# FFN Strassen stage: on-chip operand sums, slot-backed weight staging, a late residual add and a new prefetch policy

A Trainium2 kernel in Tile, reviewed for correctness before it was run.

## The reference

~~~python
import jax
import jax.numpy as jnp
from jax import lax
import numpy as np
D_MODEL = 2048
BATCH = 1
SEQ = 512
DEPTH = 1
A_HEADS = 8
A_KV_HEADS = 2
A_HEAD_DIM = 128
IDX_HEADS = 16
IDX_DIM = 64
TOPK_MAX = 256
M_HEADS = 8
M_Q_LORA = 512
M_KV_LORA = 256
M_NOPE = 128
M_ROPE = 64
M_V = 128
D_FF = 5632
CONV_W = 3
ROPE_THETA = 500000.0
ROT_FRACTION = 4
EPS = 1e-6
Q_BLOCK = 128
N_ADA = 6
IN_SIZES = (A_HEADS * A_HEAD_DIM, A_KV_HEADS * A_HEAD_DIM, A_KV_HEADS * A_HEAD_DIM,
            IDX_HEADS * IDX_DIM, IDX_DIM, IDX_HEADS,
            M_Q_LORA, M_KV_LORA, M_ROPE,
            D_MODEL, D_MODEL)
IN_DIM = sum(IN_SIZES)
IDX_W_SCALE = (IDX_HEADS * IDX_DIM) ** -0.5
kernel_name = 'hybrid_dsa_mla_convffn_adaln'
def rms_norm(t, g):
    tf = t.astype(jnp.float32)
    y = tf * lax.rsqrt(jnp.mean(tf * tf, axis=-1, keepdims=True) + EPS)
    return (y * g.astype(jnp.float32)).astype(t.dtype)
def rope_tables(pos, rot_dim):
    inv = ROPE_THETA ** (-jnp.arange(0, rot_dim, 2, dtype=jnp.float32) / rot_dim)
    ang = pos[..., None] * inv
    return jnp.cos(ang)[:, :, None, :], jnp.sin(ang)[:, :, None, :]
def apply_rope(t, cos, sin):
    r = cos.shape[-1] * 2
    tf = t[..., :r].astype(jnp.float32)
    t1, t2 = tf[..., : r // 2], tf[..., r // 2:]
    rot = jnp.concatenate([t1 * cos - t2 * sin, t2 * cos + t1 * sin], axis=-1).astype(t.dtype)
    return jnp.concatenate([rot, t[..., r:]], axis=-1)
def split_cols(t, sizes):
    offsets = np.cumsum(sizes)[:-1]
    return jnp.split(t, [int(o) for o in offsets], axis=-1)
def to_blocks(t, nb):
    b = t.shape[0]
    return jnp.moveaxis(t.reshape((b, nb, Q_BLOCK) + t.shape[2:]), 1, 0)
def from_blocks(t):
    nb, b, tq = t.shape[:3]
    return jnp.moveaxis(t, 0, 1).reshape((b, nb * tq) + t.shape[3:])
def dsa_attention(q, k, v, qi, ki, wi):
    B, S, H, dh = q.shape
    G = k.shape[2]
    n_sel = min(TOPK_MAX, S // 4)
    nb = S // Q_BLOCK
    key_pos = jnp.arange(S)
    scale = dh ** -0.5
    def block(args):
        q_b, qi_b, wi_b, start = args
        q_pos = start + jnp.arange(Q_BLOCK)
        causal = key_pos[None, :] <= q_pos[:, None]
        dots = jnp.einsum('bthd,bsd->bths', qi_b, ki, preferred_element_type=jnp.float32)
        score = jnp.einsum('bths,bth->bts', jax.nn.relu(dots), wi_b.astype(jnp.float32))
        score = jnp.where(causal[None], score, -jnp.inf)
        _, sel = lax.top_k(score, n_sel)
        valid = sel <= q_pos[None, :, None]
        k_sel = jax.vmap(lambda kk, ii: kk[ii])(k, sel)
        v_sel = jax.vmap(lambda vv, ii: vv[ii])(v, sel)
        qg = q_b.reshape(B, Q_BLOCK, G, H // G, dh)
        logits = jnp.einsum('btgrd,btkgd->btgrk', qg, k_sel,
                            preferred_element_type=jnp.float32) * scale
        logits = jnp.where(valid[:, :, None, None, :], logits, -jnp.inf)
        p = jax.nn.softmax(logits, axis=-1).astype(v.dtype)
        o = jnp.einsum('btgrk,btkgd->btgrd', p, v_sel)
        return o.reshape(B, Q_BLOCK, H * dh)
    starts = jnp.arange(nb) * Q_BLOCK
    out = lax.map(block, (to_blocks(q, nb), to_blocks(qi, nb), to_blocks(wi, nb), starts))
    return from_blocks(out)
def causal_dense_attention(q, k, v):
    B, S, H, dqk = q.shape
    dv = v.shape[-1]
    nb = S // Q_BLOCK
    key_pos = jnp.arange(S)
    scale = dqk ** -0.5
    def block(args):
        q_b, start = args
        q_pos = start + jnp.arange(Q_BLOCK)
        causal = key_pos[None, :] <= q_pos[:, None]
        logits = jnp.einsum('bthd,bshd->bhts', q_b, k, preferred_element_type=jnp.float32) * scale
        logits = jnp.where(causal[None, None], logits, -jnp.inf)
        p = jax.nn.softmax(logits, axis=-1).astype(v.dtype)
        return jnp.einsum('bhts,bshd->bthd', p, v).reshape(B, Q_BLOCK, H * dv)
    starts = jnp.arange(nb) * Q_BLOCK
    out = lax.map(block, (to_blocks(q, nb), starts))
    return from_blocks(out)
def parallel_mixers(h, w_in, g_qa, g_ka, g_mq_lat, w_mq_up, g_mkv_lat, w_mkv_up,
                    g_qm, g_km, w_pa, w_pb, w_o, rope_a, rope_i, rope_m):
    B, S, _ = h.shape
    proj = h @ w_in
    (qa, ka, va, qi, ki, wi, mq_lat, mkv_lat, mk_rope, gate_a, gate_b) = split_cols(proj, IN_SIZES)
    qa = apply_rope(rms_norm(qa.reshape(B, S, A_HEADS, A_HEAD_DIM), g_qa), *rope_a)
    ka = apply_rope(rms_norm(ka.reshape(B, S, A_KV_HEADS, A_HEAD_DIM), g_ka), *rope_a)
    va = va.reshape(B, S, A_KV_HEADS, A_HEAD_DIM)
    qi = apply_rope(qi.reshape(B, S, IDX_HEADS, IDX_DIM), *rope_i)
    ki = apply_rope(ki[:, :, None, :], *rope_i)[:, :, 0, :]
    o_a = dsa_attention(qa, ka, va, qi, ki, wi * IDX_W_SCALE)
    mq = (rms_norm(mq_lat, g_mq_lat) @ w_mq_up).reshape(B, S, M_HEADS, M_NOPE + M_ROPE)
    mkv = (rms_norm(mkv_lat, g_mkv_lat) @ w_mkv_up).reshape(B, S, M_HEADS, M_NOPE + M_V)
    mk_nope, mv = mkv[..., :M_NOPE], mkv[..., M_NOPE:]
    mk_r = jnp.broadcast_to(mk_rope[:, :, None, :], (B, S, M_HEADS, M_ROPE))
    mk = rms_norm(jnp.concatenate([mk_nope, mk_r], axis=-1), g_km)
    mq = rms_norm(mq, g_qm)
    mq = jnp.concatenate([mq[..., :M_NOPE], apply_rope(mq[..., M_NOPE:], *rope_m)], axis=-1)
    mk = jnp.concatenate([mk[..., :M_NOPE], apply_rope(mk[..., M_NOPE:], *rope_m)], axis=-1)
    o_b = causal_dense_attention(mq, mk, mv)
    merged = jax.nn.sigmoid(gate_a) * (o_a @ w_pa) + jax.nn.sigmoid(gate_b) * (o_b @ w_pb)
    return merged @ w_o
def conv_ffn(h, w_up, w_conv, b_conv, w_down):
    S = h.shape[1]
    u = h @ w_up
    up = jnp.pad(u, ((0, 0), (CONV_W - 1, 0), (0, 0)))
    conv = b_conv
    for j in range(CONV_W):
        conv = conv + w_conv[j] * up[:, j:j + S]
    gate, val = jnp.split(conv, 2, axis=-1)
    return (jax.nn.silu(gate) * val) @ w_down
def setup_inputs(seed: int = 0) -> dict:
    key = jax.random.key(seed)
    ks = jax.random.split(key, 24)
    f32 = jnp.float32
    def nrm(k, shape, scale):
        return jax.random.normal(k, shape, f32) * scale
    def gain(k, shape):
        return 1.0 + 0.02 * jax.random.normal(k, shape, f32)
    L, D = DEPTH, D_MODEL
    x = nrm(ks[0], (BATCH, SEQ, D), 1.0)
    c = nrm(ks[1], (BATCH, D), 1.0)
    offset = jax.random.randint(ks[2], (BATCH, 1), 0, 1024, dtype=jnp.int32)
    positions = (jnp.arange(SEQ, dtype=jnp.int32)[None, :] + offset).astype(jnp.int32)
    return {
        'x': x,
        'c': c,
        'positions': positions,
        'g_attn': gain(ks[3], (L, D)),
        'g_ffn': gain(ks[4], (L, D)),
        'w_ada': nrm(ks[5], (L, D, N_ADA * D), 0.5 * D ** -0.5),
        'b_ada': nrm(ks[6], (L, N_ADA * D), 0.01),
        'w_in': nrm(ks[7], (L, D, IN_DIM), D ** -0.5),
        'g_qa': gain(ks[8], (L, A_HEAD_DIM)),
        'g_ka': gain(ks[9], (L, A_HEAD_DIM)),
        'g_mq_lat': gain(ks[10], (L, M_Q_LORA)),
        'w_mq_up': nrm(ks[11], (L, M_Q_LORA, M_HEADS * (M_NOPE + M_ROPE)), M_Q_LORA ** -0.5),
        'g_mkv_lat': gain(ks[12], (L, M_KV_LORA)),
        'w_mkv_up': nrm(ks[13], (L, M_KV_LORA, M_HEADS * (M_NOPE + M_V)), M_KV_LORA ** -0.5),
        'g_qm': gain(ks[14], (L, M_NOPE + M_ROPE)),
        'g_km': gain(ks[15], (L, M_NOPE + M_ROPE)),
        'w_pa': nrm(ks[16], (L, A_HEADS * A_HEAD_DIM, D), (A_HEADS * A_HEAD_DIM) ** -0.5),
        'w_pb': nrm(ks[17], (L, M_HEADS * M_V, D), (M_HEADS * M_V) ** -0.5),
        'w_o': nrm(ks[18], (L, D, D), D ** -0.5),
        'w_up': nrm(ks[19], (L, D, 2 * D_FF), D ** -0.5),
        'w_conv': nrm(ks[20], (L, CONV_W, 2 * D_FF), CONV_W ** -0.5),
        'b_conv': nrm(ks[21], (L, 2 * D_FF), 0.01),
        'w_down': nrm(ks[22], (L, D_FF, D), D_FF ** -0.5),
    }
def reference(x, c, positions, g_attn, g_ffn, w_ada, b_ada, w_in, g_qa, g_ka,
              g_mq_lat, w_mq_up, g_mkv_lat, w_mkv_up, g_qm, g_km, w_pa, w_pb, w_o,
              w_up, w_conv, b_conv, w_down):
    pos = positions.astype(jnp.float32)
    rope_a = rope_tables(pos, A_HEAD_DIM // ROT_FRACTION)
    rope_i = rope_tables(pos, IDX_DIM // ROT_FRACTION)
    rope_m = rope_tables(pos, M_ROPE)
    c_act = jax.nn.silu(c)
    for l in range(DEPTH):
        mod = (c_act @ w_ada[l] + b_ada[l])[:, None, :]
        sh_a, sc_a, gt_a, sh_f, sc_f, gt_f = jnp.split(mod, N_ADA, axis=-1)
        h = rms_norm(x, g_attn[l]) * (1.0 + sc_a) + sh_a
        y = parallel_mixers(h, w_in[l], g_qa[l], g_ka[l], g_mq_lat[l], w_mq_up[l],
                            g_mkv_lat[l], w_mkv_up[l], g_qm[l], g_km[l], w_pa[l], w_pb[l],
                            w_o[l], rope_a, rope_i, rope_m)
        x = x + gt_a * y
        h = rms_norm(x, g_ffn[l]) * (1.0 + sc_f) + sh_f
        x = x + gt_f * conv_ffn(h, w_up[l], w_conv[l], b_conv[l], w_down[l])
    return x
_drawn_inputs = setup_inputs
def setup_inputs(seed=0):
    import zlib
    import numpy as np
    out = dict(_drawn_inputs(seed))
    spreads = {}
    factors = {'g_attn': 8.0,
     'g_ffn': 8.0,
     'b_ada': 6.117,
     'g_qa': 8.0,
     'g_ka': 8.0,
     'g_mq_lat': 8.0,
     'w_mq_up': 2.819,
     'g_mkv_lat': 8.0,
     'g_qm': 8.0,
     'g_km': 8.0,
     'b_conv': 33.7}
    for name, (base, spread) in spreads.items():
        noise = np.random.default_rng([zlib.crc32(name.encode()), seed]).standard_normal(out[name].shape)
        drawn = base * np.exp(spread * noise) if base else spread * noise
        out[name] = jnp.asarray(drawn.astype(out[name].dtype))
    for name, factor in factors.items():
        out[name] = (out[name] * factor).astype(out[name].dtype)
    return out
~~~

## The kernel before

This version passed the check below.

Parts that the change does not touch are left out, as marked.

~~~python
import math
from collections import deque
from contextlib import ExitStack, nullcontext
import concourse.bass as bass
import concourse.tile as tile
from concourse import mybir
from concourse.masks import make_identity
from concourse._compat import with_exitstack
F32 = mybir.dt.float32
F32R = mybir.dt.float32r
BF = mybir.dt.bfloat16
I32 = mybir.dt.int32
AF = mybir.ActivationFunctionType
ALU = mybir.AluOpType
AX = mybir.AxisListType
P = 128
T = 512
D = 2048
KD = D // P
EPS = 1e-6
NEG = -1e30
THETA = 500000.0
C_QA, C_KA, C_QI, C_KI = 0, 1024, 1536, 2560
C_MQ, C_MKV, C_GA, C_GB = 2640, 3152, 3472, 5520
DFF = 5632
@with_exitstack
def trunk_layer_kernel(
# ... lines 28 to 33 left out
    PRI=4000,
    GP=3,
    U1=4,
    U2=10,
    PLAN="A0 A1|A2 A3|B0 B1 B2 B3|A4 A5 A6 A7|B4 B5 B6 B7|A8 A9 A10 A11|B8 B9 B10 B11|A12 A13 A14 A15 B12 B13 B14 B15",
    TS=0.36,
    TP=1.25,
    TB=1.25,
    TO=1.25,
    HG=2,
    AFT=(-1,),
    PEU=((2, 5, 8, 11, 14),) * 2 + ((),) * 6,
    DH=(6, 6, 5, 5),
):
    nc = tc.nc
    V, A, G, PE, SP = nc.vector, nc.scalar, nc.gpsimd, nc.tensor, nc.sync
    pool = ctx.enter_context(tc.tile_pool(name="main", bufs=1))
    sm = ctx.enter_context(tc.tile_pool(name="small", bufs=6))
    psum = ctx.enter_context(tc.tile_pool(name="psum", bufs=1, space=bass.MemoryType.PSUM))
    dram = ctx.enter_context(tc.tile_pool(name="scratch", bufs=1, space=bass.MemoryType.DRAM))
# ... lines 54 to 56 left out
    def get(dt=F32):
        i = free.popleft()
        if cur[i] is None or cur[i].dtype != dt:
            cur[i] = pool.tile([P, T], dt, name=f"slot{i}", tag=f"slot{i}")
# ... lines 61 to 67 left out
    bank = [psum.tile([P, T], F32, name=f"bank{i}") for i in range(8)]
    NR, NH = 5, 3
    WB = 1104
    raw_b = [pool.tile([P, WB], F32, name=f"raw{i}") for i in range(NR)]
    hi_b = [pool.tile([P, WB], F32R, name=f"whi{i}") for i in range(NH)]
    lo_b = [pool.tile([P, WB], F32R, name=f"wlo{i}") for i in range(NH)]
# ... lines 74 to 77 left out
    def wtile(src, k0, kg, c0, n, pri=PRI, more=None):
# ... lines 79 to 95 left out
        return (hi.rearrange("p (k n) -> p k n", k=kg), lo.rearrange("p (k n) -> p k n", k=kg))
    def split(dst_hi, dst_lo, src):
        A.activation(dst_hi, src, AF.Copy)
        V.tensor_tensor(dst_lo, src, r32(dst_hi), ALU.subtract)
    def mm3(o, lh, ll, rh, rl, first, last):
        PE.matmul(o, lh, rh, start=first, stop=False)
        PE.matmul(o, lh, rl, start=False, stop=False)
# ... lines 103 to 137 left out
    ident = pool.tile([P, P], F32, name="ident")
    make_identity(nc, ident)
    ones = pool.tile([P, 1], F32, name="ones")
    V.memset(ones, 1.0)
    ones_r = pool.tile([P, P], F32R, name="ones_r")
    A.activation(ones_r, ones.to_broadcast([P, P]), AF.Copy)
    mhalf = pool.tile([P, 4], F32, name="mhalf")
# ... lines 145 to 178 left out
    col1 = pool.tile([P, P], F32, name="col1")
    col2 = pool.tile([P, 26], F32, name="col2")
    c_act = pool.tile([P, KD], F32, name="c_act")
# ... lines 182 to 184 left out
    Z = zslot[:, 0:256].bitcast(BF)
# ... lines 186 to 188 left out
    def rsqrt_mean(dst, ss, n, w):
        v = sm.tile([P, w], F32, name="rsm")
        V.tensor_scalar(v, ss, 1.0 / n, EPS, op0=ALU.mult, op1=ALU.add)
        G.tensor_tensor(dst, v, mhalf[:, :w], ALU.pow)
    ssx = pool.tile([P, 16], F32, name="ssx")
    rstd = pool.tile([P, 4], F32, name="rstd")
    junk = get()
    for tb in range(4):
        for q in range(4):
            A.activation(junk, xs[tb][q], AF.Square, accum_out=ssx[:, tb * 4 + q:tb * 4 + q + 1])
        ssr = sm.tile([P, 1], F32, name="ss1")
# ... lines 200 to 232 left out
    mod = pool.tile([P, 96], F32, name="mod")
    s_a = pool.tile([P, KD], F32, name="s_a")
    s_f = pool.tile([P, KD], F32, name="s_f")
# ... lines 236 to 270 left out
    def quarter_k(j, w):
# ... lines 272 to 278 left out
        seg = seg0[0]
        def fin(i, b, r=P):
            if last:
                t = part[name][i][0:r]
# ... lines 283 to 358 left out
    wcv = pool.tile([P, 4, 88], F32, name="wcv")
# ... lines 360 to 366 left out
    pos_c = pool.tile([P, 4], F32, name="pos_c")
    V.tensor_copy(pos_c, bank[7][:, 256:260])
    NF = 56
# ... lines 370 to 380 left out
    MAGIC = 12582912.0
    TWO_PI = 2.0 * math.pi
# ... lines 383 to 389 left out
    PIC = 3.1415925
# ... lines 391 to 421 left out
    def rope(t3, H, rot, name, tb):
        h = rot // 2
        tmp = sm.tile([P, 2, H, rot], F32, name="ropetmp", bufs=2)
# ... lines 425 to 431 left out
    AT = bank[4:8]
    MM = bank[0:4]
# ... lines 434 to 439 left out
    wi = pool.tile([P, 4, 16], F32, name="wi")
# ... lines 441 to 459 left out
    for tb in range(1, 4):
        S = (tb + 1) * P
# ... lines 462 to 489 left out
        m8 = sm.tile([P, 8], F32, name="m8")
# ... lines 491 to 499 left out
        cgt = sm.tile([P, 1], F32, name="cgt")
# ... lines 501 to 520 left out
    nsc_a = pool.tile([P, 4, 8], F32, name="nsc_a")
# ... lines 522 to 524 left out
    for tb in range(4):
        t = kva[tb]
        k3 = t[:, 0:256].rearrange("p (n d) -> p n d", n=2)
        ss = sm.tile([P, 2], F32, name="ss2")
        head_ss(ss, k3, tb)
        r = sm.tile([P, 2], F32, name="rs2")
# ... lines 531 to 533 left out
    for g in range(2):
        b = at_bank()
        for tb in range(4):
            PE.transpose(b[:, tb * P:(tb + 1) * P], kva[tb][:, g * P:(g + 1) * P], ident)
        A.activation(kaT[g], b, AF.Copy, scale=gk_col)
    def ev_qa(cb):
        def ev(tb, b):
            t = get()
            A.activation(t, b, AF.Copy)
            q3 = t.rearrange("p (n d) -> p n d", n=4)
            ss = sm.tile([P, 4], F32, name="ss4")
            head_ss(ss, q3, tb)
            n = nsc_a[:, tb, cb * 4:cb * 4 + 4]
            r = sm.tile([P, 4], F32, name="rs4")
# ... lines 548 to 553 left out
            o = get()
            A.activation(o, bb, AF.Copy, scale=gq_col)
            put(t)
            qaT[tb, cb] = o
# ... lines 558 to 574 left out
    def attend_p(qk, maskf, nsc, vf, dh, dl):
# ... lines 576 to 578 left out
        for qb in (3, 2, 1, 0):
            S = (qb + 1) * P
# ... lines 581 to 583 left out
            mn = sm.tile([P, 1], F32, name="mn")
            su = sm.tile([P, 1], F32, name="su")
            ri = sm.tile([P, 1], F32, name="ri")
            V.tensor_tensor_reduce(p, b[:, :S], maskf(qb), nsc(qb), 3e38, ALU.add, ALU.min, mn)
            A.activation(p, p, AF.Exp, bias=mn, scale=-1.0, accum_out=su)
            V.reciprocal(ri, su)
            V.tensor_scalar(p, p, ri, None, op0=ALU.mult)
        return i, pq, pt, vf, dh, dl
    def attend_pv(i, pq, pt, vf, dh, dl):
        for kc in range(4):
# ... lines 594 to 600 left out
            else:
                A.activation(d, b[:, :n], AF.Copy)
        ob = at_bank()
        for kc in range(4):
            PE.matmul(ob[:, kc * P:], vf(kc), pt[3 - kc], start=kc == 0, stop=kc == 3)
        oh, ol = att["o"][2 * i], att["o"][2 * i + 1]
        A.activation(oh, ob, AF.Copy)
        V.tensor_tensor(ol, ob, r32(oh), ALU.subtract)
        if dh is not None:
            G.dma_start(dh, oh)
            G.dma_start(dl, ol)
    oa_d = [(dram.tile([P, T], F32R, name=f"oah{i}"), dram.tile([P, T], F32R, name=f"oal{i}")) for i in range(8)]
    ob_d = [(dram.tile([P, T], F32R, name=f"obh{i}"), dram.tile([P, T], F32R, name=f"obl{i}")) for i in range(6)]
    ada_blocks = [8, 9, 10, 11, 16, 17, 18, 19, 12, 13, 14, 15, 20, 21, 22, 23]
    gst = [get(), get()]
    ada_acc = [get(), get(), get()]
    ada_in_slots = [False]
    def ada_stream():
        for n, cb in enumerate(ada_blocks):
            assert len(pend) < 3
            acc = ada_acc[n % 3]
            for kp in range(8):
                if ada_in_slots[0]:
                    ts = [get(), get()]
                    for i in range(2):
                        k = kp * 2 + i
                        SP.dma_start(ts[i], w_ada[k * P:(k + 1) * P, cb * 512:(cb + 1) * 512])
                else:
                    raw = rawq.popleft()
                    t = raw[:, 0:1024].rearrange("p (k n) -> p k n", k=2)
                    SP.dma_start(t, w_ada[kp * 2 * P:(kp + 1) * 2 * P, cb * 512:(cb + 1) * 512]
                                 .rearrange("(k p) n -> p k n", p=P))
                    ts = [t[:, 0], t[:, 1]]
# ... lines 634 to 642 left out
                else:
                    rawq.append(raw)
                yield None
            pend.append((cb, acc))
            done[0] += 1
    pend = []
    done = [0]
    stream = ada_stream()
    credit = [0.0]
    age = [0]
    def ticker(rate, fb=None):
        def tick():
            credit[0] += rate
            while credit[0] >= 1.0:
                credit[0] -= 1.0
                next(stream, None)
                age[0] = age[0] + 1 if pend else 0
                if fb and age[0] > 3:
                    flush_cols(fb())
        return tick
    gtr_d = {cb: dram.tile([P, T], F32, name=f"gtr{cb}") for cb in (8, 9, 10, 11)}
    def flush_cols(b):
        while pend:
            cb, acc = pend.pop(0)
            hi, lo = getr(), getr()
            split(hi, lo, acc)
            PE.matmul(b, ones_r, hi, start=True, stop=False)
            PE.matmul(b, ones_r, lo, start=False, stop=True)
            put(hi, lo)
            if cb in gtr_d:
                A.activation(acc, b, AF.Copy)
                G.dma_start(gtr_d[cb], acc)
            else:
# ... lines 676 to 678 left out
                s4 = sm.tile([P, 4], F32, name="ss4")
                V.tensor_reduce(s4, a3, axis=AX.X, op=ALU.add)
                mod_cols(mod[:, cb * 4:cb * 4 + 4], s4, col1[:, cb * 4:cb * 4 + 4])
    def gate_row(t, cb):
        G.dma_start(t, gtr_d[cb])
        G.dma_start(t, b_ada[0:1, cb * 512:(cb + 1) * 512].to_broadcast([P, T]), accum_op=ALU.add)
    def reload(d):
        pairs = []
        for dh, dl in d:
            th, tl = getr(), getr()
            G.dma_start(th, dh)
            G.dma_start(tl, dl)
            pairs.append((th, tl))
        return pairs
    gate_d = [dram.tile([P, T], F32, name=f"gate{k}") for k in range(2 * KD)]
    for m in range(3):
        G.dma_start(gate_d[m], part["B"][4 + m])
        put(part["B"][4 + m])
    def ev_store(dst, j0):
        def ev(m, b):
# ... lines 699 to 701 left out
            else:
                A.activation(t, b, AF.Copy)
            G.dma_start(dst[j0 + m], t)
        return ev
    krot = pool.tile([P, 4, 64], F32, name="krot")
    ss_kr = pool.tile([P, 4], F32, name="ss_kr")
    kvT = [(getr(), getr()) for _ in range(2)]
    gmq, gmkv = col2[:, 16:20], col2[:, 20:22]
    def lat_rows(t, n, i):
        ss = sm.tile([P, 1], F32, name="ss1")
        A.activation(sq[i % 2][:, :n], t[:, :n], AF.Square, accum_out=ss)
        r = sm.tile([P, 1], F32, name="rs1")
        rsqrt_mean(r, ss, n, 1)
        V.tensor_scalar(t[:, :n], t[:, :n], r, None, op0=ALU.mult)
    def lat_T(ts, dst, gcol, k0=0):
        for k, (hi, lo) in enumerate(dst, k0):
            b = at_bank()
            for tb in range(4):
                PE.transpose(b[:, tb * P:(tb + 1) * P], ts[tb][:, k * P:(k + 1) * P], ident)
            A.activation(hi, b, AF.Copy, scale=gcol[:, k:k + 1])
            V.scalar_tensor_tensor(lo, b, gcol[:, k:k + 1], r32(hi), op0=ALU.mult, op1=ALU.subtract)
    ml = [get() for _ in range(4)]
    def ev_mkv(tb, b):
        t = ml[tb]
        A.activation(t[:, :320], b, AF.Copy)
        lat_rows(t, 256, tb)
        A.activation(sq[tb % 2][:, 0:64], t[:, 256:320], AF.Square, accum_out=ss_kr[:, tb:tb + 1])
# ... lines 729 to 734 left out
    def ev_mq(tb, b):
        A.activation(ml2[tb], b, AF.Copy)
        lat_rows(ml2[tb], 512, tb)
    lin_tm(w_in, C_MQ, 512, h, KD, MM, ev_mq)
    mq_d = [(dram.tile([P, T], F32R, name=f"mqh{i}"), dram.tile([P, T], F32R, name=f"mql{i}")) for i in range(4)]
    for k, (dh, dl) in enumerate(mq_d):
        hi, lo = getr(), getr()
        lat_T(ml2, [(hi, lo)], gmq, k)
# ... lines 743 to 761 left out
    for hd in range(9):
        if hd < 8:
            g = hd // 4
            def qk(o, qb, S, hd=hd, g=g):
                PE.matmul(o[:, :S], qaT[qb, g][:, (hd % 4) * P:(hd % 4 + 1) * P], kaT[g][:, :S], start=True, stop=True)
            state = attend_p(qk, lambda qb: mask[qb], lambda qb, hd=hd: nsc_a[:, qb, hd:hd + 1],
                             lambda kc, g=g: kva[kc][:, 256 + g * P:256 + (g + 1) * P], *oa_d[hd])
        fill(1, 1)
        if prev:
# ... lines 771 to 780 left out
    HT = T // 2
    KH = KD // 2
    WN = KH * P
    def sums(ts, n):
        return [tuple(x[:, (k % 2) * HT:(k % 2 + 1) * HT] for x in ts[n][k // 2]) for k in range(KH)]
    def quarter(act, k0, c0):
        return [(act[k0 + k][0][:, c0:c0 + HT], act[k0 + k][1][:, c0:c0 + HT]) for k in range(KH)]
    def operands(act, ts):
        return (quarter(act, 0, 0), quarter(act, KH, 0), quarter(act, KH, HT)) + tuple(sums(ts, n) for n in range(4))
    def sum_tiles(raw, ts):
        for n in range(4):
            hi, lo = getr(), getr()
            split(hi, lo, raw[n])
            ts[n].append((hi, lo))
            put(raw[n])
    class Pair:
        def __init__(self, rs, load, fin, K=KH, scale=None, plus=None):
            self.rs, self.load, self.fin, self.K, self.scale, self.plus = rs, load, fin, K, scale, plus
    def seven(work, pairs_of_banks, hook=None):
        def pair_steps(n, p):
            bx, by = pairs_of_banks[n % len(pairs_of_banks)]
            X, Y, Z = bx[:, :HT], by[:, :HT], by[:, HT:]
            L, E = {}, {}
            W = p.K * P
            g1, g2 = p.scale or (None, None)
            r11, r21, r22, t1, t2, t3, t4 = p.rs
            def load(blk):
                t = rawq.popleft()
                SP.dma_start(t[:, :W], p.load(blk))
                return t
            def hilo(t):
                i = cnt["wt"] % NH
                cnt["wt"] += 1
                hi, lo = hi_b[i][:, :W], lo_b[i][:, :W]
                split(hi, lo, t[:, :W])
                return hi, lo
            def comb(o, a, b, op):
                V.tensor_tensor(o[:, :W], a[:, :W], b[:, :W], op)
            def copy(o, b, g, x):
                if x is not None:
                    V.scalar_tensor_tensor(o, b, g, x, op0=ALU.mult, op1=ALU.add)
                elif g is not None:
                    A.activation(o, b, AF.Copy, scale=g)
                else:
                    A.activation(o, b, AF.Copy)
            def plus(o, b, g, x):
                if g is not None:
                    V.scalar_tensor_tensor(o, b, g, x, op0=ALU.mult, op1=ALU.add)
                else:
                    V.tensor_tensor(o, b, x, ALU.add)
            def p1():
                L[11] = load(0)
                L[21] = load(1)
                x = p.plus() if p.plus else (None, None)
                E["x"] = x
                for i in range(2):
                    for h in range(2):
                        E[f"x{i + 1}{h}"] = None if x[i] is None else x[i][:, h * HT:(h + 1) * HT]
                return hilo(L[11])
            def p7():
                s3 = rawq.popleft()
                comb(s3, L[21], L[11], ALU.subtract)
                r = hilo(s3)
                rawq.append(s3)
                L[22] = load(3)
                return r
            def p6():
                comb(L[21], L[21], L[22], ALU.add)
                comb(L[11], L[21], L[11], ALU.subtract)
                r = hilo(L[11])
                L[12] = load(2)
                return r
            def p2():
                return hilo(L[12])
            def p5():
                r = hilo(L[21])
                comb(L[12], L[12], L[11], ALU.subtract)
                rawq.append(L[11])
                rawq.append(L[21])
                return r
            def p4():
                r = hilo(L[22])
                rawq.append(L[22])
                return r
            def p3():
                r = hilo(L[12])
                rawq.append(L[12])
                return r
            def e1():
                E["s"] = get()
                copy(E["s"][:, :HT], X, g1, E["x10"])
            def e7():
                copy(E["s"][:, HT:], Y, g2, E["x21"])
            def e6():
                E["s6"] = get()
                copy(E["s6"][:, :HT], X, g2, E["x20"])
            def e2():
                E["u1"] = get()
                plus(E["u1"][:, :HT], Z, g1, E["s"][:, :HT])
            def e5():
                E["u2"] = get()
                plus(E["u2"][:, HT:], X, g2, E["s"][:, HT:])
                put(E["s"])
            def e4():
                plus(E["u2"][:, :HT], Y, g2, E["s6"][:, :HT])
                put(E["s6"])
            def e3():
                copy(E["u1"][:, HT:], X, g1, E["x11"])
                if p.plus:
                    put(*E["x"])
                p.fin(E["u1"], E["u2"])
            return ((p1, X, r11, e1, True), (p7, Y, t3, e7, True), (p6, X, t2, e6, False), (p2, Z, r21, e2, False),
                    (p5, X, t1, e5, False), (p4, Y, t4, e4, False), (p3, X, r22, e3, False))
        steps = [st + (p.K,) for n, p in enumerate(work) for st in pair_steps(n, p)]
        AHEAD = 2
        ready = {}
        for q in range(len(steps) + AHEAD):
            if q < len(steps):
                ready[q] = steps[q][0]()
            if q < AHEAD:
                continue
            _, o, r, ev, first, K = steps[q - AHEAD]
            wh, wl = ready.pop(q - AHEAD)
            assert len(r) == K
            for k in range(K):
                ks = slice(k * P, (k + 1) * P)
                rh, rl = r[k]
                last = k == K - 1
                PE.matmul(o, wh[:, ks], rh, start=first and k == 0, stop=False, skip_group_check=True)
                PE.matmul(o, wh[:, ks], rl, start=False, stop=False, skip_group_check=True)
                PE.matmul(o, wl[:, ks], rh, start=False, stop=last, skip_group_check=True)
            ev()
            if hook:
                hook(q - AHEAD, len(steps))
    put(*gst)
    put(*sq)
    h_sums = [[], [], [], []]
    for i in range(KH // 2):
        raw = [get() for _ in range(4)]
        ta, tb_ = get(), get()
        for j in range(2):
            k, o = 2 * i + j, slice(j * HT, (j + 1) * HT)
            for t, (hi, lo) in ((ta, h[k]), (tb_, h[k + KH])):
                V.tensor_tensor(t, r32(hi), r32(lo), ALU.add)
            V.tensor_tensor(raw[0][:, o], ta[:, HT:], ta[:, :HT], ALU.subtract)
            V.tensor_tensor(raw[1][:, o], tb_[:, HT:], raw[0][:, o], ALU.subtract)
            V.tensor_tensor(raw[2][:, o], ta[:, :HT], raw[1][:, o], ALU.subtract)
            V.tensor_tensor(raw[3][:, o], tb_[:, :HT], raw[1][:, o], ALU.subtract)
        put(ta, tb_)
        sum_tiles(raw, h_sums)
    G0 = 3 + 4 * GP
    def gate_out(i):
        def fin(u1, u2):
            G.dma_start(gate_d[G0 + 2 * i], u1)
            G.dma_start(gate_d[G0 + 2 * i + 1], u2)
            put(u1, u2)
        return fin
    mqT = []
    def reload_mq():
        for t in h[:KH]:
            put(*t)
        mqT.extend(reload(mq_d))
    gate_tick = ticker(TS, at_bank)
    def gate_hook(q, n):
        gate_tick()
        if q == n - 7:
            reload_mq()
    rs = operands(h, h_sums)
    seven([Pair(rs, lambda blk, i=i: w_gs[i, blk], gate_out(i)) for i in range((31 - G0) // 2)],
          ((MM[0], MM[1]), (MM[2], MM[3])), gate_hook)
    for t in h[KH:] + [x for ts in h_sums for x in ts]:
        put(*t)
    gst = [get(), get()]
    sq = [get(), get()]
    pairs = {}
    def up_pair(hp):
# ... lines 957 to 963 left out
        def ev_up(tb, b, kn=kn, vv=vv, kr3=kr3, two=two):
            b4 = b.rearrange("p (n e d) -> p n e d", n=2, e=2)
            k3 = two(kn, tb)
            A.activation(k3, b4[:, :, 0, :], AF.Copy)
            V.tensor_copy(two(vv, tb), b4[:, :, 1, :])
            ss = sm.tile([P, 2], F32, name="ss2")
            head_ss(ss, k3, tb)
            V.tensor_scalar(ss, ss, ss_kr[:, tb:tb + 1], None, op0=ALU.add)
            r = sm.tile([P, 2], F32, name="rs2")
# ... lines 973 to 979 left out
        for a in range(2):
            b = at_bank()
            for tb in range(4):
                PE.transpose(b[:, tb * P:(tb + 1) * P], two(kn, tb)[:, a, :], ident)
            A.activation(kT[a], b, AF.Copy, scale=gkm_col)
        b = at_bank()
        for tb in range(4):
            PE.transpose(b[:, tb * P:(tb + 1) * P], kr[:, tb * P:(tb + 1) * P], ident)
        split(*kTr, b)
        put(*kn)
        put(kr)
# ... lines 991 to 993 left out
        nsc_b = sm.tile([P, 4, 2], F32, name="nsc_b", bufs=3)
        def ev_qup(tb, b, qn=qn, qr3=qr3, nsc_b=nsc_b, two=two):
            b3 = b.rearrange("p (n d) -> p n d", n=2)
            q3 = two(qn, tb)
            A.activation(q3, b3[:, :, 0:P], AF.Copy)
            V.tensor_copy(qr3[:, tb], b3[:, :, P:192])
            ss = sm.tile([P, 2], F32, name="ss2")
# ... lines 1001 to 1004 left out
            r = sm.tile([P, 2], F32, name="rs2")
# ... lines 1006 to 1011 left out
        for a in range(2):
            b = at_bank()
            for tb in range(4):
                PE.transpose(b[:, tb * P:(tb + 1) * P], two(qn, tb)[:, a, :], ident)
            A.activation(qT[a], b, AF.Copy, scale=gqm_col)
        b = at_bank()
        for tb in range(4):
            PE.transpose(b[:, tb * P:(tb + 1) * P], qr[:, tb * P:(tb + 1) * P], ident)
        split(*qTr, b)
        put(*qn)
        put(qr)
        pairs[hp] = (qT, qTr, kT, kTr, vv, nsc_b, two)
    def attend_pair(hp):
        qT, qTr, kT, kTr, vv, nsc_b, two = pairs.pop(hp)
        for a in range(2):
            rs = slice(a * 64, (a + 1) * 64)
            def qk(o, qb, S, a=a, rs=rs, qT=qT, qTr=qTr, kT=kT, kTr=kTr):
                qs = slice(qb * P, (qb + 1) * P)
                (qh, ql), (kh, kl) = qTr, kTr
                W = max(S, 256)
                PE.matmul(o[:, :W], qh[rs, qs], kh[rs, :W], start=True, stop=False)
                PE.matmul(o[:, :W], qh[rs, qs], kl[rs, :W], start=False, stop=False)
                PE.matmul(o[:, :S], qT[a][:, qs], kT[a][:, :S], start=False, stop=False)
                PE.matmul(o[:, :W], ql[rs, qs], kh[rs, :W], start=False, stop=True)
            attend(qk, lambda qb: Z[:, 384 - qb * P:512], lambda qb, a=a, n=nsc_b: n[:, qb, a:a + 1],
                   lambda kc, a=a, vv=vv, two=two: two(vv, kc)[:, a, :], *(ob_d[hp * 2 + a] if hp < 3 else (None, None)))
        put(*vv)
        put(*kT)
        put(*qT)
        put(*kTr, *qTr)
    pa_d = [dram.tile([P, T], F32, name=f"pa{k}") for k in range(KD)]
    def pa_block(cb):
        flush_cols(MM[3])
        lin_fm(w_pa, cb * 512, oa, 8, MM, ev_store(pa_d, cb * 4), tick=ticker(TP))
    ada_in_slots[0] = False
    up_pair(0)
    oa = reload(oa_d)
# ... lines 1049 to 1063 left out
    put(tslot[1], tslot[2], zslot)
    ob = reload(ob_d) + [tuple(att["o"][0:2]), tuple(att["o"][2:4])]
    mg = []
    def load_gates(cb):
        ts = []
        for m in range(4):
# ... lines 1070 to 1077 left out
            put(g)
            ts.append((a, b))
        return ts
    def ev_pb(ts):
        def ev(m, b):
# ... lines 1083 to 1085 left out
            hi, lo = getr(), getr()
            split(hi, lo, a)
            put(a, g)
            mg.append((hi, lo))
        return ev
    for cb in range(4):
# ... lines 1092 to 1096 left out
    ss1 = pool.tile([P, 16], F32, name="ss1x")
    x1_d = [dram.tile([P, T], F32, name=f"x1_{k}") for k in range(KD)]
    x1 = []
    x1T = []
    sqt = get()
    tmp_o = [get(), get()]
    def ev_o(db):
# ... lines 1104 to 1106 left out
        for tb in range(4):
            G.dma_start(xs[tb], x[tb * P:(tb + 1) * P, db * 512:(db + 1) * 512])
        x1.append(xs)
        def ev(tb, b):
            t = tmp_o[tb % 2]
# ... lines 1112 to 1117 left out
    def x1_T(db, bk):
        for m in range(4):
            for tb in range(4):
                PE.transpose(bk[m][:, tb * P:(tb + 1) * P], x1[db][tb][:, m * P:(m + 1) * P], ident)
            t = get()
            A.activation(t, bk[m], AF.Copy)
            G.dma_start(x1_d[db * 4 + m], t)
            x1T.append(t)
        put(*x1[db])
    for db in range(4):
        bk = half()
        flush_cols(bk[3])
        lin_tm(w_o, db * 512, 512, mg, KD, bk, ev_o(db), tick=ticker(TO))
    while next(stream, 0) is None:
        pass
    for db in range(3):
# ... lines 1134 to 1137 left out
    ssr2 = sm.tile([P, 4], F32, name="ss4")
    V.tensor_reduce(ssr2, ss1.rearrange("p (t q) -> p t q", t=4), axis=AX.X, op=ALU.add)
    rstd2 = pool.tile([P, 4], F32, name="rstd2")
    rsqrt_mean(rstd2, ssr2, D, 4)
    bk = half()
    flush_cols(bk[3])
    V.scalar_tensor_tensor(s_f, mod[:, 64:80], 1.0, col1[:, 112:128], op0=ALU.add, op1=ALU.mult)
    rbc2 = bcast_rows(rstd2, bk[2])
    x1_T(3, half())
# ... lines 1147 to 1149 left out
    for k in range(KD):
        t = x1T[k]
        hi, lo = getr(), getr()
        with tc.issue_after(lo_i[k - HG].ins) if k >= HG else nullcontext():
            V.scalar_tensor_tensor(t, t, s_f[:, k:k + 1], rbc2, op0=ALU.mult, op1=ALU.mult)
        A.activation(hi, t, AF.Identity, bias=mod[:, 48 + k:49 + k])
        lo_i.append(V.scalar_tensor_tensor(lo, t, mod[:, 48 + k:49 + k], r32(hi), op0=ALU.add, op1=ALU.subtract))
        h2.append((hi, lo))
    put(rbc2)
    def conv(j, b):
        t = get()
        A.activation(t, b, AF.Identity, bias=wcv[:, 3, j:j + 1], scale=wcv[:, 2, j:j + 1])
        V.scalar_tensor_tensor(t[:, 1:], b[:, :T - 1], wcv[:, 1, j:j + 1], t[:, 1:], op0=ALU.mult, op1=ALU.add)
        V.scalar_tensor_tensor(t[:, 2:], b[:, :T - 2], wcv[:, 0, j:j + 1], t[:, 2:], op0=ALU.mult, op1=ALU.add)
        return t
    NF_ = DFF // P
    NG = DFF // 512
    KINDS = ("r11", "t3", "t2", "r21", "t1", "t4", "r22")
    f_d = {n: [dram.tile([P, HT], F32, name=f"f{n}_{i}") for i in range(NF_ // 2)] for n in KINDS}
    def f_out(j, t):
        i = j // 2
        q1, q2 = t[:, :HT], t[:, HT:]
        neg = get()
        n1, n2 = neg[:, :HT], neg[:, HT:]
        def add(n, v):
            G.dma_start(f_d[n][i], v, accum_op=ALU.add)
        if j % 2 == 0:
            A.activation(neg, t, AF.Copy, scale=-1.0)
            G.dma_start(f_d["t1"][i], q2)
            G.dma_start(f_d["t4"][i], q2)
            G.dma_start(f_d["t2"][i], q1)
            G.dma_start(f_d["t3"][i], q2)
            G.dma_start(f_d["r11"][i], q1)
            add("t1", n1)
            add("t4", n1)
            add("t2", n2)
        else:
            A.activation(n2, q2, AF.Copy, scale=-1.0)
            G.dma_start(f_d["r21"][i], q1)
            G.dma_start(f_d["r22"][i], q2)
            add("t4", q1)
            add("t2", q2)
            add("t3", n2)
            add("t4", n2)
        put(t, neg)
    tsum = [[], [], [], []]
    def sum_step(i):
        raw = [get() for _ in range(4)]
        for j in range(2):
            k, o = 2 * i + j, slice(j * HT, (j + 1) * HT)
            ta, tb_ = x1T[k], x1T[k + KH]
            b1, b2 = mod[:, 48 + k:49 + k], mod[:, 48 + k + KH:49 + k + KH]
            V.tensor_tensor(raw[0][:, o], ta[:, HT:], ta[:, :HT], ALU.subtract)
            V.scalar_tensor_tensor(raw[1][:, o], tb_[:, HT:], b2, raw[0][:, o], op0=ALU.add, op1=ALU.subtract)
            V.scalar_tensor_tensor(raw[2][:, o], ta[:, :HT], b1, raw[1][:, o], op0=ALU.add, op1=ALU.subtract)
            V.scalar_tensor_tensor(raw[3][:, o], tb_[:, :HT], b2, raw[1][:, o], op0=ALU.add, op1=ALU.subtract)
            put(ta, tb_)
        sum_tiles(raw, tsum)
    steps_done = [0]
    def sum_tick():
        steps_done[0] += 1
        if steps_done[0] in (2, 4, 6, 10):
            sum_step(len(tsum[0]))
    def up_group(grp):
        gt = []
        def ev_g(m, b):
            t = conv(grp * 4 + m, b)
            A.activation(t, t, AF.Silu)
            gt.append(t)
        bk = half()
        flush_cols(bk[3])
        lin_fm(w_up, grp * 512, h2, KD, bk, ev_g, tick=sum_tick)
        def ev_v(m, b):
            t = conv(44 + grp * 4 + m, b)
            V.tensor_tensor(t, t, gt[m], ALU.mult)
            f_out(grp * 4 + m, t)
            put(gt[m])
        lin_fm(w_up, 512 + grp * 512, h2, KD, half(), ev_v, tick=sum_tick)
    put(*ada_acc)
    up_group(0)
    def ffn_out(i):
        def fin(u1, u2):
            j = 4 + i
            g = conv(j, u1)
            put(u1)
            A.activation(g, g, AF.Silu)
            v = conv(44 + j, u2)
            put(u2)
            V.tensor_tensor(v, v, g, ALU.mult)
            f_out(j, v)
            put(g)
        return fin
    base = [sum(DH[:c]) for c in range(len(DH))]
    ops = [{n: [] for n in KINDS} for _ in DH]
    held_by = [{n: [] for n in KINDS} for _ in DH]
    todo = deque((c, n) for c in range(len(DH)) for n in KINDS)
    coming = deque()
    def load_set():
        c, n = todo.popleft()
        ts = []
        for i in range(DH[c]):
            if i % 2 == 0:
                ts.append(get())
            SP.dma_start(ts[-1][:, (i % 2) * HT:(i % 2 + 1) * HT], f_d[n][base[c] + i])
        coming.append((c, n, ts))
    def split_set():
        c, n, ts = coming.popleft()
        for i, t in enumerate(ts):
            hi, lo = getr(), getr()
            w = min(T, (DH[c] - 2 * i) * HT)
            split(hi[:, :w], lo[:, :w], t[:, :w])
            put(t)
            held_by[c][n] += [hi, lo]
            ops[c][n] += [(hi[:, o:o + HT], lo[:, o:o + HT]) for o in range(0, w, HT)]
    def need(c):
        return (DH[c] + 1) // 2
    def ahead(left):
        c = todo[0][0] if todo else coming[0][0] if coming else None
        if c is None or left > 35 or left > 8 and left % 2:
            return
        if coming and len(free) >= 2 * need(coming[0][0]) + SPARE:
            split_set()
        if todo and todo[0][0] <= c and len(coming) < 2 and len(free) >= need(todo[0][0]) + SPARE:
            load_set()
    SPARE = 8
    def up_hook(q, n):
        last = q - (n - 7)
        if last == 0:
            for t in h2[:KH]:
                put(*t)
        elif last in (1, 2, 4, 5):
            for t in tsum[{1: 2, 2: 1, 4: 0, 5: 3}[last]]:
                put(*t)
        elif last == 6:
            for t in h2[KH:]:
                put(*t)
        ahead(n - q)
    all_banks = [(bank[2 * i], bank[2 * i + 1]) for i in range(4)]
    rs = operands(h2, tsum)
    work = [Pair(rs, lambda blk, i=i: w_ups[i, blk], ffn_out(i)) for i in range(NF_ - 4)]
    n_up = len(work) * 7
    def down_pair(c, j):
        def fin(u1, u2):
            for i, u in enumerate((u1, u2)):
                n = 2 * j + i
                if c < len(DH) - 1:
                    G.dma_start(x1_d[n], u, accum_op=ALU.add)
                else:
                    SP.dma_start(out[n * P:(n + 1) * P, :], u)
            put(u1, u2)
        def plus():
            ts = [get(), get()]
            for i in range(2):
                G.dma_start(ts[i], x1_d[2 * j + i])
            return ts
        o = ops[c]
        return Pair(tuple(o[n] for n in ("r11", "r21", "r22", "t1", "t2", "t3", "t4")),
                    lambda blk: w_downs[c][j, blk], fin, K=DH[c],
                    scale=(mod[:, 80 + 2 * j:81 + 2 * j], mod[:, 81 + 2 * j:82 + 2 * j]),
                    plus=plus if c == len(DH) - 1 else None)
    work += [down_pair(c, j) for c in range(len(DH)) for j in range(KD // 2)]
    def hook(q, n):
        if q < n_up:
            up_hook(q, n_up)
            return
        c, r = divmod(q - n_up, 56)
        if r >= 49:
            put(*held_by[c][KINDS[r - 49]])
        ahead(0 if (coming or todo or [(0,)])[0][0] == c else 56 - r)
    seven(work, all_banks, hook)
_INS = ['x', 'c', 'positions', 'g_attn', 'g_ffn', 'w_ada', 'b_ada', 'w_in', 'g_qa', 'g_ka', 'g_mq_lat',
        'w_mq_up', 'g_mkv_lat', 'w_mkv_up', 'g_qm', 'g_km', 'w_pa', 'w_pb', 'w_o', 'w_up', 'w_conv',
        'b_conv', 'w_down']
_FLAT = {'x', 'w_ada', 'w_in', 'w_mq_up', 'w_mkv_up', 'w_pa', 'w_pb', 'w_o', 'w_up', 'w_conv', 'w_down'}
def kernel(**inputs):
    import numpy as _np
    import concourse.bacc as _bacc
    from concourse.bass_utils import run_bass_kernel_spmd as _run
    nc = _bacc.Bacc("TRN2", target_bir_lowering=False, num_devices=1, dynamic_dma_scratch_size=4096)
    arrays, args = {}, []
    def given(name, a):
        a = _np.ascontiguousarray(a)
        arrays[f"in_{name}"] = a
        args.append(nc.dram_tensor(f"in_{name}", a.shape, mybir.dt.from_np(a.dtype), kind="ExternalInput").ap())
    def pack(a, cols):
        b = _np.stack([_np.stack([a[:, c:c + P] for c in pair]) for pair in cols])
        n = a.shape[0] // (2 * P)
        b = b.reshape(len(cols), 2, 2, n, P, P).transpose(0, 2, 1, 4, 3, 5)
        return b.reshape(len(cols), 4, P, n * P)
    for name in _INS:
        a = _np.asarray(inputs[name])
        if name in _FLAT:
            a = a.reshape(a.shape[1:])
        if name == "w_up":
            given("w_up", _np.concatenate([a[:, 0:512], a[:, DFF:DFF + 512]], axis=1))
            cols = [(j * P, DFF + j * P) for j in range(4, DFF // P)]
            given("w_ups", pack(a, cols))
        elif name == "w_down":
            dn, k0, ds = a.reshape(DFF // (2 * P), 2, P, D), 0, []
            for n in (6, 6, 5, 5):
                b = dn[k0:k0 + n].transpose(1, 0, 2, 3).reshape(2 * n * P, D)
                given(f"w_down{k0}", pack(b, [(j * P, (j + 1) * P) for j in range(0, KD, 2)]))
                ds.append(args.pop())
                k0 += n
            args.append(ds)
        elif name == "w_in":
            given(name, a)
            given("w_gs", pack(a, [(C_GA + j * P, C_GA + (j + 1) * P) for j in range(15, 31, 2)]))
        else:
            given(name, a)
    args.append(nc.dram_tensor("out_0", (D, T), F32, kind="ExternalOutput").ap())
# ... lines 1361 to 1365 left out
~~~

## The change

The seven-product FFN stage used to build the down projection's operand sums with accumulating DMAs into seven DRAM tiles per block pair. The vector engine now forms them from the even and odd activation tiles, and they are stored in four DRAM tiles. For most up-projection pairs, two of the staged weight blocks move from the raw buffers into free 512-column slots, so later loads can start sooner. The residual of the last down chunk is added when the pair finishes, and operand sets for the next chunk are loaded earlier and split at a paced rate.

~~~diff
--- before.py
+++ after.py
@@ -793,34 +793,50 @@
             split(hi, lo, raw[n])
             ts[n].append((hi, lo))
             put(raw[n])
     class Pair:
-        def __init__(self, rs, load, fin, K=KH, scale=None, plus=None):
-            self.rs, self.load, self.fin, self.K, self.scale, self.plus = rs, load, fin, K, scale, plus
+        def __init__(self, rs, load, fin, K=KH, scale=None, slots=False):
+            self.rs, self.load, self.fin, self.K, self.scale, self.slots = rs, load, fin, K, scale, slots
     def seven(work, pairs_of_banks, hook=None):
         def pair_steps(n, p):
             bx, by = pairs_of_banks[n % len(pairs_of_banks)]
             X, Y, Z = bx[:, :HT], by[:, :HT], by[:, HT:]
             L, E = {}, {}
             W = p.K * P
             g1, g2 = p.scale or (None, None)
             r11, r21, r22, t1, t2, t3, t4 = p.rs
-            def load(blk):
-                t = rawq.popleft()
-                SP.dma_start(t[:, :W], p.load(blk))
+            def new(slots=False):
+                if slots:
+                    return [(get(), 0, T), (get(), T, W)]
+                return [(rawq.popleft(), 0, W)]
+            def done(t):
+                if len(t) == 1:
+                    rawq.append(t[0][0])
+                else:
+                    put(*(x[0] for x in t))
+            def part(t, lo, hi):
+                for b, x, y in t:
+                    if x <= lo and hi <= y:
+                        return b[:, lo - x:hi - x]
+            def cuts(*ts):
+                return [(x, y) for _, x, y in max(ts, key=len)]
+            def load(blk, slots=False):
+                t = new(slots)
+                for b, x, y in t:
+                    SP.dma_start(b[:, :y - x], p.load(blk)[:, x:y])
                 return t
             def hilo(t):
                 i = cnt["wt"] % NH
                 cnt["wt"] += 1
                 hi, lo = hi_b[i][:, :W], lo_b[i][:, :W]
-                split(hi, lo, t[:, :W])
+                for x, y in cuts(t):
+                    split(hi[:, x:y], lo[:, x:y], part(t, x, y))
                 return hi, lo
             def comb(o, a, b, op):
-                V.tensor_tensor(o[:, :W], a[:, :W], b[:, :W], op)
-            def copy(o, b, g, x):
-                if x is not None:
-                    V.scalar_tensor_tensor(o, b, g, x, op0=ALU.mult, op1=ALU.add)
-                elif g is not None:
+                for x, y in cuts(o, a, b):
+                    V.tensor_tensor(part(o, x, y), part(a, x, y), part(b, x, y), op)
+            def copy(o, b, g):
+                if g is not None:
                     A.activation(o, b, AF.Copy, scale=g)
                 else:
                     A.activation(o, b, AF.Copy)
             def plus(o, b, g, x):
@@ -830,51 +846,46 @@
                     V.tensor_tensor(o, b, x, ALU.add)
             def p1():
                 L[11] = load(0)
                 L[21] = load(1)
-                x = p.plus() if p.plus else (None, None)
-                E["x"] = x
-                for i in range(2):
-                    for h in range(2):
-                        E[f"x{i + 1}{h}"] = None if x[i] is None else x[i][:, h * HT:(h + 1) * HT]
                 return hilo(L[11])
             def p7():
-                s3 = rawq.popleft()
+                s3 = new(p.slots)
                 comb(s3, L[21], L[11], ALU.subtract)
                 r = hilo(s3)
-                rawq.append(s3)
+                done(s3)
                 L[22] = load(3)
                 return r
             def p6():
                 comb(L[21], L[21], L[22], ALU.add)
                 comb(L[11], L[21], L[11], ALU.subtract)
                 r = hilo(L[11])
-                L[12] = load(2)
+                L[12] = load(2, p.slots)
                 return r
             def p2():
                 return hilo(L[12])
             def p5():
                 r = hilo(L[21])
                 comb(L[12], L[12], L[11], ALU.subtract)
-                rawq.append(L[11])
-                rawq.append(L[21])
+                done(L[11])
+                done(L[21])
                 return r
             def p4():
                 r = hilo(L[22])
-                rawq.append(L[22])
+                done(L[22])
                 return r
             def p3():
                 r = hilo(L[12])
-                rawq.append(L[12])
+                done(L[12])
                 return r
             def e1():
                 E["s"] = get()
-                copy(E["s"][:, :HT], X, g1, E["x10"])
+                copy(E["s"][:, :HT], X, g1)
             def e7():
-                copy(E["s"][:, HT:], Y, g2, E["x21"])
+                copy(E["s"][:, HT:], Y, g2)
             def e6():
                 E["s6"] = get()
-                copy(E["s6"][:, :HT], X, g2, E["x20"])
+                copy(E["s6"][:, :HT], X, g2)
             def e2():
                 E["u1"] = get()
                 plus(E["u1"][:, :HT], Z, g1, E["s"][:, :HT])
             def e5():
@@ -884,11 +895,9 @@
             def e4():
                 plus(E["u2"][:, :HT], Y, g2, E["s6"][:, :HT])
                 put(E["s6"])
             def e3():
-                copy(E["u1"][:, HT:], X, g1, E["x11"])
-                if p.plus:
-                    put(*E["x"])
+                copy(E["u1"][:, HT:], X, g1)
                 p.fin(E["u1"], E["u2"])
             return ((p1, X, r11, e1, True), (p7, Y, t3, e7, True), (p6, X, t2, e6, False), (p2, Z, r21, e2, False),
                     (p5, X, t1, e5, False), (p4, Y, t4, e4, False), (p3, X, r22, e3, False))
         steps = [st + (p.K,) for n, p in enumerate(work) for st in pair_steps(n, p)]
@@ -1164,35 +1173,26 @@
         return t
     NF_ = DFF // P
     NG = DFF // 512
     KINDS = ("r11", "t3", "t2", "r21", "t1", "t4", "r22")
-    f_d = {n: [dram.tile([P, HT], F32, name=f"f{n}_{i}") for i in range(NF_ // 2)] for n in KINDS}
-    def f_out(j, t):
+    KEPT = {"r11": (0, 0), "r21": (1, 0), "r22": (1, 1), "t1": (2, 0), "t2": (2, 1), "t3": (3, 0), "t4": (3, 1)}
+    f_d = [[dram.tile([P, T if n else HT], F32, name=f"f{n}_{i}") for n in range(4)] for i in range(NF_ // 2)]
+    first_of = []
+    def f_out(j, b):
         i = j // 2
-        q1, q2 = t[:, :HT], t[:, HT:]
-        neg = get()
-        n1, n2 = neg[:, :HT], neg[:, HT:]
-        def add(n, v):
-            G.dma_start(f_d[n][i], v, accum_op=ALU.add)
         if j % 2 == 0:
-            A.activation(neg, t, AF.Copy, scale=-1.0)
-            G.dma_start(f_d["t1"][i], q2)
-            G.dma_start(f_d["t4"][i], q2)
-            G.dma_start(f_d["t2"][i], q1)
-            G.dma_start(f_d["t3"][i], q2)
-            G.dma_start(f_d["r11"][i], q1)
-            add("t1", n1)
-            add("t4", n1)
-            add("t2", n2)
-        else:
-            A.activation(n2, q2, AF.Copy, scale=-1.0)
-            G.dma_start(f_d["r21"][i], q1)
-            G.dma_start(f_d["r22"][i], q2)
-            add("t4", q1)
-            add("t2", q2)
-            add("t3", n2)
-            add("t4", n2)
-        put(t, neg)
+            first_of.append(b)
+            G.dma_start(f_d[i][0], b[:, :HT])
+            return
+        a = first_of.pop()
+        p, q = get(), get()
+        V.tensor_tensor(p[:, :HT], a[:, HT:], a[:, :HT], ALU.subtract)
+        V.tensor_tensor(p[:, HT:], b[:, HT:], p[:, :HT], ALU.subtract)
+        V.tensor_tensor(q[:, :HT], a[:, HT:], b[:, HT:], ALU.subtract)
+        V.tensor_tensor(q[:, HT:], b[:, :HT], p[:, HT:], ALU.subtract)
+        for n, t in ((1, b), (2, p), (3, q)):
+            G.dma_start(f_d[i][n], t)
+        put(a, b, p, q)
     tsum = [[], [], [], []]
     def sum_step(i):
         raw = [get() for _ in range(4)]
         for j in range(2):
@@ -1249,9 +1249,10 @@
         ts = []
         for i in range(DH[c]):
             if i % 2 == 0:
                 ts.append(get())
-            SP.dma_start(ts[-1][:, (i % 2) * HT:(i % 2 + 1) * HT], f_d[n][base[c] + i])
+            m, o = KEPT[n]
+            SP.dma_start(ts[-1][:, (i % 2) * HT:(i % 2 + 1) * HT], f_d[base[c] + i][m][:, o * HT:(o + 1) * HT])
         coming.append((c, n, ts))
     def split_set():
         c, n, ts = coming.popleft()
         for i, t in enumerate(ts):
@@ -1262,17 +1263,19 @@
             held_by[c][n] += [hi, lo]
             ops[c][n] += [(hi[:, o:o + HT], lo[:, o:o + HT]) for o in range(0, w, HT)]
     def need(c):
         return (DH[c] + 1) // 2
-    def ahead(left):
-        c = todo[0][0] if todo else coming[0][0] if coming else None
-        if c is None or left > 35 or left > 8 and left % 2:
+    made = [0]
+    def ahead(left, last):
+        c = (coming or todo or [(9,)])[0][0]
+        if c > last or left > 50:
             return
-        if coming and len(free) >= 2 * need(coming[0][0]) + SPARE:
+        n, spare = need(c), 8 if c else 6
+        if coming and coming[0][0] <= c and len(free) >= 2 * n + spare and (left <= 8 or left % 4 == 0 and made[0] < 4):
+            made[0] = (made[0] + 1) % 7
             split_set()
-        if todo and todo[0][0] <= c and len(coming) < 2 and len(free) >= need(todo[0][0]) + SPARE:
+        while todo and todo[0][0] <= c and len(coming) < (3 if c or len(free) > 15 else 1) and len(free) >= n + spare:
             load_set()
-    SPARE = 8
     def up_hook(q, n):
         last = q - (n - 7)
         if last == 0:
             for t in h2[:KH]:
@@ -1282,41 +1285,42 @@
                 put(*t)
         elif last == 6:
             for t in h2[KH:]:
                 put(*t)
-        ahead(n - q)
+        ahead(n - q, 0)
     all_banks = [(bank[2 * i], bank[2 * i + 1]) for i in range(4)]
     rs = operands(h2, tsum)
-    work = [Pair(rs, lambda blk, i=i: w_ups[i, blk], ffn_out(i)) for i in range(NF_ - 4)]
+    work = [Pair(rs, lambda blk, i=i: w_ups[i, blk], ffn_out(i), slots=i < NF_ - 10) for i in range(NF_ - 4)]
     n_up = len(work) * 7
     def down_pair(c, j):
-        def fin(u1, u2):
-            for i, u in enumerate((u1, u2)):
-                n = 2 * j + i
-                if c < len(DH) - 1:
+        ns = (2 * j, 2 * j + 1)
+        x1 = []
+        def load(blk):
+            if c == len(DH) - 1 and not x1:
+                for n in ns:
+                    x1.append(get())
+                    G.dma_start(x1[-1], x1_d[n])
+            return w_downs[c][j, blk]
+        def fin(*us):
+            for i, (n, u) in enumerate(zip(ns, us)):
+                if x1:
+                    V.tensor_tensor(u, u, x1[i], ALU.add)
+                    SP.dma_start(out[n * P:(n + 1) * P, :], u)
+                else:
                     G.dma_start(x1_d[n], u, accum_op=ALU.add)
-                else:
-                    SP.dma_start(out[n * P:(n + 1) * P, :], u)
-            put(u1, u2)
-        def plus():
-            ts = [get(), get()]
-            for i in range(2):
-                G.dma_start(ts[i], x1_d[2 * j + i])
-            return ts
+            put(*us, *x1)
         o = ops[c]
-        return Pair(tuple(o[n] for n in ("r11", "r21", "r22", "t1", "t2", "t3", "t4")),
-                    lambda blk: w_downs[c][j, blk], fin, K=DH[c],
-                    scale=(mod[:, 80 + 2 * j:81 + 2 * j], mod[:, 81 + 2 * j:82 + 2 * j]),
-                    plus=plus if c == len(DH) - 1 else None)
+        return Pair(tuple(o[n] for n in ("r11", "r21", "r22", "t1", "t2", "t3", "t4")), load, fin, K=DH[c],
+                    scale=tuple(mod[:, 80 + n:81 + n] for n in ns))
     work += [down_pair(c, j) for c in range(len(DH)) for j in range(KD // 2)]
     def hook(q, n):
         if q < n_up:
             up_hook(q, n_up)
             return
         c, r = divmod(q - n_up, 56)
         if r >= 49:
             put(*held_by[c][KINDS[r - 49]])
-        ahead(0 if (coming or todo or [(0,)])[0][0] == c else 56 - r)
+        ahead(0 if (coming or todo or [(0,)])[0][0] == c else 56 - r, c + 1)
     seven(work, all_banks, hook)
 _INS = ['x', 'c', 'positions', 'g_attn', 'g_ffn', 'w_ada', 'b_ada', 'w_in', 'g_qa', 'g_ka', 'g_mq_lat',
         'w_mq_up', 'g_mkv_lat', 'w_mkv_up', 'g_qm', 'g_km', 'w_pa', 'w_pb', 'w_o', 'w_up', 'w_conv',
         'b_conv', 'w_down']
~~~

## The check

The check is the build for the chip, then a run in the instruction-level simulator with its race detector on. The run must end, and the outputs must be finite and agree with the reference within bounds. The ways it can end:

A. it passes
B. a data race: two accesses to the same memory (SBUF, PSUM or DRAM) that nothing orders, a PSUM bank conflict among them
C. a semaphore race: a wait that different increments can meet, or an increment or clear that is not ordered with a wait and can change what the wait sees
D. deadlock or hang: instructions wait on each other for ever, whether the build finds the cycle, the simulator stops, or the run times out
E. NaN or inf turns up in an output or on the way
F. wrong values: finite, but they differ from the reference by more than the check allows
G. a read of memory that was never written or still holds another tile's data, or an access out of bounds
H. the build refuses the kernel: no space, an operand or instruction that the hardware rules do not allow, or a check of the builder such as low-precision accumulation
I. the chip stops the program with an error

## The review, before the run

**Operand algebra.** Write a1, a2 for the halves of the even tile and b1, b2 for those of the odd tile.
- The old DMAs gave t1 = a2−a1, t2 = a1−a2+b2, t3 = a2−b2 and t4 = a2−a1+b1−b2.
- The new code writes `p[:, :HT]` = a2−a1, `p[:, HT:]` = b2−t1, `q[:, :HT]` = a2−b2 and `q[:, HT:]` = b1−t2. All four match.
- `KEPT` maps b to r21/r22, p to t1/t2 and q to t3/t4. r11 reads the HT-wide tile at offset 0. Both halves of p and q are written before the store.

**Even/odd order.** `first_of` needs j even, then j+1. `up_group` yields j = 0..3 through `gt[m]`, which already relies on order, and the pairs run j = 4..43. At most one tile waits, and 44 is even.

**Split staging.** W is 1024 for the up pairs, so `new(True)` gives the ranges (0,512) and (512,1024).
- `cuts` takes the longest list, so mixed raw/slot operands in p7 and p5 are cut at 512, and `part` always finds a covering piece.
- `done` sends one-piece lists to `rawq` and the others to `put`. L11, L21 and L22 stay raw; s3 and L12 use slots.
- The local `part` and `done` shadow outer names only inside `pair_steps`, which does not need the outer ones.

**Slot exhaustion (least trusted).** `free.popleft()` on an empty deque would stop the build, and the slot total is not shown.
- The up phase holds h2 (32) and tsum (32), 64 slots.
- A slot-using odd pair peaks at 6 more: a, two for L12, s, s6, u1. Its `f_out` peaks at 5: g, a, b, p, q. `up_group(0)` peaks at 7: a, b, p, q and three gates.
- The gate stage, which passed before, appears to hold 64 for h and h_sums, plus ada_acc 3, kvT 4, tslot[1] and tslot[2] 2, zslot 1 and working tiles 4. That puts the total near 80 and leaves about 16 here.
- For chunk 0, a load needs free ≥ 3+6 and leaves at least 6. A split needs 12, dips to 8 and ends at 9. The last slot-using pair, i = 33, starts with 1 held and peaks at 6, a growth of 5. Later up pairs peak at 5.
- Chunks 1 to 3 leave at least 8. Chunk 3, with its two residual tiles per pair, moves between 2 and 7 held. This fits.

**Operands ready in time (`assert len(r) == K`).** In the last seven up steps `up_hook` frees 16, 8, 8, 0, 8, 8, 16 slots. `ahead` may split one set per call from left = 8 down, so r11 is ready before the first down product, and sets follow at one per step.
- With about 80 slots, a later chunk gets about 3 early splits and 3 loaded sets. From r = 49 each hook returns 6 slots and a split costs 3 net, so all seven finish near r = 52.
- `made` wraps at 7, one chunk. The sentinel 9 always exceeds `last`.

**f_d read before written.** Chunk 0 loads start at q = 230, pair 32, and need j ≤ 11, stored long before. Later chunks load after the whole up phase. Tile tracks the DRAM tiles.

**Residual.** x10, x11, x20 and x21 used to reach exactly the four quadrants of u1 and u2, so `V.tensor_tensor(u, u, x1[i], ALU.add)` is equivalent. `x1` is local to each pair and is filled once, by the first `load`. The read of `x1_d` follows the accumulates of chunks 0 to 2 through tracked DRAM tiles.

**Reuse in flight.** Every `put` comes after the last use in program order, including DMAs out. Tile orders later writers, so no slot cycle appears.

**PSUM.** The steps, banks and start flags are unchanged. `copy` is now always on ScalarE, as it was for the earlier chunks.

**Numerics.** The sums stay fp32, only in a different order.

Chances: A 89, B 2, C 0.5, D 2, E 0.5, F 2, G 1, H 2.5, I 0.5.

Forecast: A

## The result

The version passed the check. It also gave the right result on a Trainium2 chip.

## Which parts matter

Each of these was run through the same check:

- the change without its part at lines 1168 to 1253 (from `f_d = {n: [dram.tile([P, HT], F32, name=f"f{n}_{i}") for i in range(NF`) of the kernel before: passed the check

## Why

**Result.** The version passed the check and was right on the chip. One variant was also run: the change without its `f_d`, `f_out` and `load_set` part. It passed too, so the new staging, late residual and prefetch policy also work with the old seven-tile store. The reverse, the new store with the old staging and policy, was not run. The rest comes from reading the code.

**Operand sums.** With halves a1, a2 of the even tile and b1, b2 of the odd one, the four vector instructions in `f_out` give:
- t1 = a2−a1
- t2 = b2−t1
- t3 = a2−b2
- t4 = b1−t2

Expanded, these are the sums the accumulating DMAs used to build. `V.tensor_tensor(q[:, HT:], b[:, :HT], p[:, HT:], ALU.subtract)` reads t2 only after it is written, and Tile orders that dependence. A swapped operand, or a swapped pair in `KEPT`, would give finite wrong values.

**Mixed pieces.** For up pairs W is 1024, so a slot-backed block has the ranges (0,512) and (512,1024). `cuts` takes the longest list, so a raw block is cut at the same column and `part` always finds a covering piece. Had `comb` taken its cuts from a raw operand, `part` would have returned None for the slot one.

**Raw buffers.** A plain pair holds at most four: L11, L21, L22 and L12. A slot pair holds three. `NR` is 5, and each pair returns its buffers before the next pair's first load, so the pairs alone do not exhaust the raw buffers.

**Slots.** A slot-using odd pair peaks at a, two for L12, s, s6 and u1, which is six. Prefetch for chunk 0 leaves at least six, through `spare = 8 if c else 6`. Prefetch starts at q = 230, in pair 32. The last slot-using pair is i = 33, since `slots=i < NF_ - 10`, and it grows by five from its one held tile. A reserve below that growth could have left `free.popleft()` without a slot.

**Operands in time.** `KINDS` lists the sets in the order in which `pair_steps` returns its products. `ahead` splits at most one set per call once `left <= 8`, and the last seven up steps free slots at six of seven calls. Each set only has to be whole by its own step, which `assert len(r) == K` checks at build. The build passed, so every set was ready.

**Stores before loads.** Chunk 0 reads tiles made from j = 0 to 11, the last from up pair i = 7. Its loads start in pair 32. `last` is 0 during the up phase, so chunk 1 cannot start before the down phase. Chunks 1 and 2 read tiles up to j = 33, stored in up pair 29, before prefetch starts. A larger `last` would therefore have put at risk chunk 3, which needs tiles up to j = 43, and only if prefetch had got that far.

**Residual.** The old code added one quadrant of the residual to each quadrant of u1 and u2. `V.tensor_tensor(u, u, x1[i], ALU.add)` adds the whole. `and not x1` makes the four calls of `load` fetch it once. The last accumulate into those `x1_d` tiles is issued 48 steps earlier, and Tile tracks the DRAM tile. The list is not shared between pairs, so each pair adds its own rows.

**Not settled.** The total number of slots stands in left-out lines, so the margin is an estimate. No run measures the closest approach to an empty `free`, and no timing is shown.

## On a chip

For this version a chip run is reported right. Its margins under other timing stay open, and nothing shown measures them. In general the Trainium skill's page "DMA: Bandwidth & Descriptors" says that the ordering a kernel author has between DMAs is the completion semaphore and that an accumulating DMA does not hold its destination between read and write. This stage's remaining `G.dma_start(x1_d[n], u, accum_op=ALU.add)` and the later read of `x1_d` therefore rest on the waits that Tile emits.

## The review in hindsight

The forecast was right. The deciding step was the slot count: a peak of six for a slot-using odd pair, a growth of five against the six that chunk 0's prefetch leaves, and the last such pair at i = 33. The expansion of the four sums and the check of which tiles chunk 0 may read closed the wrong-value and unwritten-read cases.

The weakest link was "That puts the total near 80", inferred from an earlier stage because the slot lines are left out. The review marked this area as least trusted, and the build passing its asserts and pops agrees with it.

One gap is real but harmless: the review said which blocks stay raw but did not count `rawq`. The count is four at most for a plain pair and three for a slot pair, against `NR` of 5. The variant run shows that the verdict did not hang on the new store, since the rest passes without it.

## What to carry to other kernels

When accumulating transfers are replaced by on-chip sums, expand every signed sum and check each stored half against the index table that reads it back. When a buffer class starts drawing from a pool that a prefetcher also uses, compare the largest growth of all holders with the reserve the prefetcher leaves, at every trip where both are active. When prefetch is moved earlier, find, for each load, the last store it needs, check that the store comes first in program order, and check that a tracked dependence or a semaphore wait orders the two; a distance in steps does not.
